# A change to a kernel

A Trainium2 kernel in raw Bass. Each change is traced through the code before it is run; then its result is given, and at the end why.

## The inputs

From the reference program:

~~~python
D_MODEL = 1024
BATCH = 1
SEQ = 256
DEPTH = 1
N_META = 16
CONV_W = D_MODEL // 2
CONV_GROUPS = 8
LRU_W = D_MODEL // 2
LRU_HEADS = 8
D_MIX = CONV_W + LRU_W
D_IN = 2 * CONV_W + 2 * LRU_W
CONV_K = 31
LRU_CONV_K = 4
RG_C = 8.0
N_EXPERTS = 32
TOP_K = 4
D_EXPERT = D_MODEL
SWIGLU_ALPHA = 1.702
SWIGLU_LIMIT = 7.0
NORM_EPS = 1e-6
LN_EPS = 1e-5
kernel_name = "hymba_conformer_rglru_moe_block"
_drawn_inputs = setup_inputs
def setup_inputs(seed: int = 0) -> dict:
    key = jax.random.key(seed)
    ks = jax.random.split(key, 24)
    f32 = jnp.float32
    L = DEPTH
    nrm = lambda k, shape, fan_in: jax.random.normal(k, shape, f32) * (fan_in ** -0.5)
    small = lambda k, shape, s=0.02: jax.random.normal(k, shape, f32) * s
    blk = LRU_W // LRU_HEADS
    u = jax.random.uniform(ks[14], (L, LRU_W), f32, 0.9, 0.999)
    a0 = u ** (1.0 / RG_C)
    lam = jnp.log(a0) - jnp.log1p(-a0)
    return {
        "x": jax.random.normal(ks[0], (BATCH, SEQ, D_MODEL), f32),
        "meta_tokens": jax.random.normal(ks[1], (N_META, D_MODEL), f32),
        "g_mix": 1.0 + small(ks[2], (L, D_MODEL)),
        "w_in": nrm(ks[3], (L, D_MODEL, D_IN), D_MODEL),
        "conv_dw_w": nrm(ks[4], (L, CONV_K, CONV_W), CONV_K),
        "conv_dw_b": small(ks[5], (L, CONV_W)),
        "conv_ln_g": 1.0 + small(ks[6], (L, CONV_W)),
        "conv_ln_b": small(ks[7], (L, CONV_W)),
        "lru_conv_w": nrm(ks[8], (L, LRU_CONV_K, LRU_W), LRU_CONV_K),
        "lru_conv_b": small(ks[9], (L, LRU_W)),
        "lru_wa": nrm(ks[10], (L, LRU_HEADS, blk, blk), blk),
        "lru_ba": small(ks[11], (L, LRU_W)),
        "lru_wx": nrm(ks[12], (L, LRU_HEADS, blk, blk), blk),
        "lru_bx": small(ks[13], (L, LRU_W)),
        "lru_lambda": lam,
        "w_out": nrm(ks[15], (L, D_MIX, D_MODEL), D_MIX),
        "g_ffn": 1.0 + small(ks[16], (L, D_MODEL)),
        "w_router": nrm(ks[17], (L, D_MODEL, N_EXPERTS), D_MODEL),
        "b_router": small(ks[18], (L, N_EXPERTS), 0.01),
        "w_gate_up": nrm(ks[19], (L, N_EXPERTS, D_MODEL, 2 * D_EXPERT), D_MODEL),
        "b_gate_up": small(ks[20], (L, N_EXPERTS, 2 * D_EXPERT)),
        "w_down": nrm(ks[21], (L, N_EXPERTS, D_EXPERT, D_MODEL), D_EXPERT),
        "b_down": small(ks[22], (L, N_EXPERTS, D_MODEL)),
        "g_final": 1.0 + small(ks[23], (D_MODEL,)),
    }
def setup_inputs(seed=0):
    import zlib
    import numpy as np
    out = dict(_drawn_inputs(seed))
    spreads = {}
    factors = {'lru_ba': 14.985, 'lru_bx': 10.75, 'b_gate_up': 5.563, 'b_down': 6.398, 'g_final': 8.45}
    for name, (base, spread) in spreads.items():
        noise = np.random.default_rng([zlib.crc32(name.encode()), seed]).standard_normal(out[name].shape)
        drawn = base * np.exp(spread * noise) if base else spread * noise
        out[name] = __import__('jax').numpy.asarray(drawn.astype(out[name].dtype))
    for name, factor in factors.items():
        out[name] = (out[name] * factor).astype(out[name].dtype)
    return out
~~~

## The kernel

This version passes the check below. Parts that the changes do not touch are left out, as marked.

~~~python
import concourse.bass as bass
from concourse import mybir
from concourse.alu_op_type import AluOpType as ALU
from contextlib import ExitStack
import numpy as np
f32 = mybir.dt.float32
bf16 = mybir.dt.bfloat16
i32 = mybir.dt.int32
ACT = mybir.ActivationFunctionType
AX = mybir.AxisListType
P = 128
D = 1024
KD = D // P
META = 16
SEQ = 256
# ... lines 16 to 18 left out
CC = CW // P
# ... lines 20 to 23 left out
NE = 32
TOPK = 4
F2 = 2 * D
SLOTS = 64
# ... lines 28 to 59 left out
def build(nc, x, meta, g_mix, w_in, cdw, cdb, clg, clb, lcw, lcb, lwa, lba, lwx, lbx, lam,
          w_out, g_ffn, w_router, b_router, w_gu, b_gu, w_dn, b_dn, g_final, const, out):
    ctx = ExitStack()
    with ctx:
        def sb(name, cols, dt=f32):
            return ctx.enter_context(nc.sbuf_tensor(name, [P, cols], dt))
        def sem(name):
            return ctx.enter_context(nc.semaphore(name))
        gu_ring = ctx.enter_context(nc.sbuf_tensor("gu_ring", [P, 2, KD, F2], f32))
        dn_ring = ctx.enter_context(nc.sbuf_tensor("dn_ring", [P, 2, KD, D], f32))
        xh = ctx.enter_context(nc.sbuf_tensor("xh", [P, TT, D], f32))
        reg3 = sb("reg3", KD * T)
        reg4 = sb("reg4", CC * 302 + T)
        bgu = sb("bgu", 512)
# ... lines 74 to 85 left out
        early = dn_ring[:, 0, :, :].rearrange("p k n -> p (k n)")
        xg = early[:, 0:KD * T].rearrange("p (k t) -> p k t", k=KD)
        rb = early[:, KD * T:(KD + 1) * T]
        gate0 = early[:, (KD + 1) * T:(KD + 2) * T]
        o = 4 * D
        uT = early[:, o:o + KD * T].rearrange("p (k t) -> p k t", k=KD)
        sq_scr = early[:, o:o + 2 * D]
        o += KD * T
        yc = early[:, o:o + CC * SEQ].rearrange("p (c t) -> p c t", c=CC)
        o += CC * SEQ
        lnr = early[:, o:o + SEQ]
        o += SEQ
        tri = early[:, o:o + P]
        scr = gu_ring[:, 0, 0:CC, :]
        rx = scr[:, :, 0:275]
        rg, lu, ltau, li, lr = (scr[:, :, 276 + T * i:276 + T * (i + 1)] for i in range(5))
        metah = gu_ring[0:META, 1, KD - 1, 0:D]
        vrow = gu_ring[0:NV, 1, KD - 2, 0:CW]
        grow = gu_ring[0:NG, 1, KD - 2, CW:CW + P]
        o = 0
        gpad = reg4[:, o:o + CC * 302].rearrange("p (c t) -> p c t", c=CC)
        o += CC * 302
        sig = reg4[:, o:o + T]
        lnsq = gpad[:, :, 0:SEQ]
        mixl = lnsq
        bdiag = xh[:, 0, :].rearrange("p (c n) -> p c n", c=2 * CC)
        dg = yc[:, 0, :].rearrange("p (t n) -> p t n", t=TT)
# ... lines 113 to 130 left out
        last_sigm = gu_ring[:, 1, 4, 0:512]
# ... lines 132 to 140 left out
        selb = small(SLOTS)
# ... lines 142 to 169 left out
        top32 = slice(3 * NE, P)
# ... lines 171 to 184 left out
        outb = gu_ring[:, 1, 2, :].rearrange("p (t d) -> p t d", t=TT)
        sqb = gu_ring[:, 1, 3, :].rearrange("p (t d) -> p t d", t=TT)
        pair = [ctx.enter_context(nc.psum_tensor(f"bank{i}", [P, 1024], f32)) for i in range(2)]
        bank = [pair[i // 2][:, 512 * (i % 2):512 * (i % 2) + 512] for i in range(4)]
        bank += [ctx.enter_context(nc.psum_tensor(f"bank{i}", [P, 512], f32)) for i in range(4, 8)]
        accb = [[bank[0], bank[1]], [bank[2], bank[3]]]
        gub = [bank[4], bank[5]]
# ... lines 192 to 200 left out
            return colv[:, c * NV + v:c * NV + v + 1]
        def gcol(k):
            return colv[:, CC * NV + k:CC * NV + k + 1]
        id_in, x_in, meta_in = sem("id_in"), [sem("x_in0"), sem("x_in1")], sem("meta_in")
        g_in, lam_in, vec_in, cst_in = sem("g_in"), sem("lam_in"), sem("vec_in"), sem("cst_in")
        tri_ok, selb_ok = sem("tri_ok"), sem("selb_ok")
        lruw_in, route_in, bgu_in = sem("lruw_in"), sem("route_in"), sem("bgu_in")
        win_in = [[sem(f"win_in{p}_{b}") for b in range(2)] for p in range(2 + (KD - 2) // 2)]
        wout_in = [sem(f"wout_in{j}") for j in range(4)]
        gu_in = [[sem(f"gu_in{s}_{j}") for j in range(GP)] for s in range(2)]
# ... lines 211 to 216 stand in the diff
        wout_used = sem("wout_used")
        dv = sem("dve_step")
        bd_zero, wr_ok = sem("bd_zero"), sem("wr_ok")
        set_ok, g_ps, g_ok, vecT, vec_ok = sem("set_ok"), sem("g_ps"), sem("g_ok"), sem("vecT"), sem("vec_ok")
        sq0_ok, ms_ok, rt_ok, dg_ok, rb_ps = sem("sq0_ok"), sem("ms_ok"), sem("rt_ok"), sem("dg_ok"), sem("rb_ps")
        xT_ps, xT_dve, xT_act, uT_ok = sem("xT_ps"), sem("xT_dve"), sem("xT_act"), sem("uT_ok")
        zg_ps, z_ps, zg_act, z_dve, zx_act, zr_act = (sem(n) for n in ("zg_ps", "z_ps", "zg_act", "z_dve", "zx_act", "zr_act"))
        tap_act, rx_zero = sem("tap_act"), sem("rx_zero")
        prod_act, sum_pool = sem("prod_act"), sem("sum_pool")
        sp_act, sp_pool = sem("sp_act"), sem("sp_pool")
        lu_ok, lg_ps, lg_act, lr_act, la_act = sem("lu_ok"), sem("lg_ps"), sem("lg_act"), sem("lr_act"), sem("la_act")
        sq_ok, rinv_ok = sem("sq_ok"), sem("rinv_ok")
        yc_ok, mean_ps, xc_ok, sq2_ok, var_ps = (sem(n) for n in ("yc_ok", "mean_ps", "xc_ok", "sq2_ok", "var_ps"))
        lns_ok, yn_ok = sem("lns_ok"), sem("yn_ok")
        mixc_ok, mixl_ok, h_ps, h_ok = sem("mixc_ok"), sem("mixl_ok"), sem("h_ps"), sem("h_ok")
        hsq_ok, lgp_ps, lgT_ok, lgn_ps = sem("hsq_ok"), sem("lgp_ps"), sem("lgT_ok"), sem("lgn_ps")
        rt2_ok, rinv2_ok, back_ps, xn_ok = sem("rt2_ok"), sem("rinv2_ok"), sem("back_ps"), sem("xn_ok")
        ex_in, ex_ok, mask_ok, pos_ps = sem("ex_in"), sem("ex_ok"), sem("mask_ok"), sem("pos_ps")
        x_dve, x_pe, fx_ok, q_ok = sem("x_dve"), sem("x_pe"), sem("fx_ok"), sem("q_ok")
        oh_ok, gath_ps, xg_ok = sem("oh_ok"), sem("gath_ps"), sem("xg_ok")
        xgc_ok, xgT_ps = sem("xgc_ok"), sem("xgT_ps")
        first_ps, first_ok, sqs_ok = sem("first_ps"), sem("first_ok"), sem("sqs_ok")
        glu_ok, gu_read, sg_ok, act_ok = sem("glu_ok"), sem("gu_read"), sem("sg_ok"), sem("act_ok")
        gT_ps, gT_ok, aT_ps, aT_ok = sem("gT_ps"), sem("gT_ok"), sem("aT_ps"), sem("aT_ok")
        y_ps, y_ok = sem("y_ps"), sem("y_ok")
        tail_in, gfin_in, fin_dve, fin_sq, fin_ev, bd_ps, ms3_ok, rt3_ok, inv3_ok, out_ok, out_act, out_done = (
            sem(n) for n in ("tail_in", "gfin_in", "fin_dve", "fin_sq", "fin_ev", "bd_ps", "ms3_ok", "rt3_ok", "inv3_ok",
                             "out_ok", "out_act", "out_done"))
# ... lines 245 to 251 stand in the diff
            return gu_v[e, :, PK * F2 * j:PK * F2 * (j + 1)]
        def gu_half(s, j):
            return gu_ring[:, s, 4 * j:4 * j + 4, :].rearrange("p k n -> p (k n)")
# ... lines 255 to 265 stand in the diff
            first = p - p % 2
            both = gu_ring[:, 0, first:first + 2, :].rearrange("p a f -> p (a f)").rearrange("p (k b n) -> p k b n", k=KD, b=2)
            return both[:, :, :, P * (p % 2):P * (p % 2 + 1)]
        def win_sem(p, b):
            return win_in[p if p < 2 else 1 + p // 2][b]
        vec_rows = [(V_CW, 16, cdw[0, 0:16, :]), (V_CW + 16, TAPS - 16, cdw[0, 16:TAPS, :]), (V_CB, 1, cdb), (V_LG, 1, clg), (V_LB, 1, clb), (V_LW, LTAPS, lcw[0]),
                    (V_LCB, 1, lcb), (V_BA, 1, lba), (V_BX, 1, lbx)]
        block = ctx.enter_context(nc.Block())
        @block.sync
        def _(sp):
            sp.dma_start(cst[:, C_ID:C_ID + P], const[:, C_ID:C_ID + P]).then_inc(id_in, 16)
# ... lines 277 to 282 left out
            def win_pair(p):
                both = gu_ring[:, 0, p:p + 2, :].rearrange("p a f -> p (a f)").rearrange("p (k b n) -> p k b n", k=KD, b=2)
                for b in (1, 0):
                    src = w_in_v[:, :, 2 * (p // CC) + b, p % CC:p % CC + 2, :].rearrange("p k c n -> p k (c n)")
                    sp.dma_start(both[:, :, b, :], src).then_inc(win_sem(p, b), 16)
            win_single(0)
            for r, n, src in vec_rows:
                sp.dma_start(vrow[r:r + n, :], src).then_inc(vec_in, 16)
# ... lines 291 to 299 left out
            for w, src in enumerate((lwa, lwx)):
                s4 = src[0].rearrange("(c h) i j -> h i c j", h=2)
                for h in range(2):
                    sp.dma_start(bdiag[64 * h:64 * h + 64, CC * w:CC * (w + 1), 64 * h:64 * h + 64], s4[h]).then_inc(lruw_in, 16)
            wout_load(1)
            first_load(0)
            sp.dma_start(wr, w_router[0].rearrange("(k p) e -> p k e", p=P)).then_inc(route_in, 16)
            sp.dma_start(brow, b_router[0].partition_broadcast(P)).then_inc(route_in, 16)
            sp.dma_start(gffn[:, :], g_ffn[0].rearrange("(p k) -> p k", p=P)).then_inc(route_in, 16)
            first_load(1)
            sp.dma_start(cst[:, P:], const[:, P:C_COLS]).then_inc(cst_in, 16)
# ... lines 311 to 320 stand in the diff
            first_load(3)
            for b in range(2):
                sp.dma_start(tails[64 + 32 * b:96 + 32 * b, :], b_dn[0, :, 512 * b:512 * b + 512]).then_inc(tail_in, 16)
            sp.dma_start(gfin_rows, g_final.rearrange("(b n) -> b n", b=2)).then_inc(gfin_in, 16)
            def gu_quarters(s, e, free):
                for j in range(GP):
                    sp.wait_ge(gu_used[s], free[j])
                    sp.dma_start(gu_slot(s, j), gu_rows(e, j)).then_inc(gu_in[s][j], 16)
            def gu_single_rows(e):
                for j in range(GP):
                    k = PK * j
                    if j == 0:
                        for b in range(2):
                            sp.wait_ge(row_used, b + 1)
                            sp.dma_start(half_row(gu_ring[:, 1, 0, :], b), half_row(gu_v[e, :, 0:F2], b)).then_inc(row_in[0], 16)
                    else:
                        sp.wait_ge(row_used, j + 2)
                        sp.dma_start(gu_ring[:, 1, k, :], gu_v[e, :, F2 * k:F2 * (k + 1)]).then_inc(row_in[j], 16)
                    sp.wait_ge(gu_used[1], j + 1)
                    sp.dma_start(gu_ring[:, 1, k + 1, :], gu_v[e, :, F2 * (k + 1):F2 * (k + 2)]).then_inc(gu_in[1][j], 16)
            def gu_part(s, e, free, j):
                sp.wait_ge(gu_used[s], free + j)
                sp.dma_start(gu_half(s, j), gu_half_rows(e, j)).then_inc(guh_in[s][j], 16)
            def gu_load(s, e, free):
                for j in range(2):
                    gu_part(s, e, free, j)
            def dn_load(s, e, done):
                sp.wait_ge(dn_used, done + 1)
# ... lines 349 to 354 stand in the diff
            sp.wait_ge(z_ps, 1)
            dn_piece(0, 1, 0, 4, dq_in[0][0])
            def second_load(j):
                sp.dma_start(gu_slot(0, j), gu_rows(1, j)).then_inc(gu_in[0][j], 16)
            sp.wait_ge(z_ps, CC + 2)
            second_load(2)
            sp.wait_ge(z_ps, KD)
            second_load(3)
            dn_piece(0, 1, 4, 6, dq_in[0][2])
            sp.wait_ge(mixl_ok, 2)
            second_load(0)
            sp.wait_ge(wout_used, 2)
            dn_piece(1, 0, 0, 4, dq_in[1][0])
            sp.wait_ge(tri_ok, 2)
# ... lines 369 to 380 left out
            dn_piece(1, 2, 2, 4, dq_in[1][1])
            sp.wait_ge(row_used, GP + 4)
            dn_piece(1, 2, 4, 6, dq_in[1][2])
            sp.wait_ge(y_ps, 1)
            dn_piece(1, 2, 6, 8, dq_in[1][3])
            gu_quarters(0, 3, (1, 2, 3, 4))
            dn_load(0, 3, 1)
            gu_quarters(1, 4, (5, 6, 7, 8))
            dn_load(1, 4, 2)
            gu_load(0, 5, 5)
# ... lines 391 to 399 stand in the diff
            sp.wait_ge(dn_used, NE - 2)
            dn_piece(0, NE - 1, 0, 1, dq_in[0][0])
            dn_piece(0, NE - 1, 1, 2, row_in[1])
            dn_piece(0, NE - 1, 2, 4, dq_in[0][1])
            sp.wait_ge(y_ps, NE - 2)
            dn_piece(0, NE - 1, 4, 6, dq_in[0][2])
            dn_piece(0, NE - 1, 6, 7, dq_in[0][3])
            dn_piece(0, NE - 1, 7, 8, row_in[2])
            sp.wait_ge(q_ok, 1)
            n_x = sp.value_load(qi[0:1, XCOLS:XCOLS + 1], min_val=0, max_val=XCOLS - 1)
            with sp.If(n_x > 0):
                with sp.Fori(0, n_x) as q:
                    e = sp.value_load(qi[0:1, bass.ds(q, 1)], min_val=0, max_val=NE - 1)
                    gu_load(0, e, q * 2 + (NE + 1))
                    dn_load(0, e, q + (NE - 1))
            for i, (t, b) in enumerate(((0, 0), (0, 1), (1, 1))):
                h = slice(512 * b, 512 * b + 512)
# ... lines 417 to 420 left out
        def _(pool):
            G = nc.gpsimd
            done = [0]
            def after(ins):
                done[0] += 1
                ins.then_inc(sp_pool, 1)
                pool.wait_ge(sp_pool, done[0])
            pool.wait_ge(lam_in, 16)
            after(G.tensor_scalar(spt[3], lamc, -1.0, 0.0, ALU.mult, ALU.max))
            after(G.tensor_scalar(spt[2], lamc, 0.0, None, ALU.max))
            after(G.tensor_tensor(spt[0], spt[3], spt[2], ALU.add))
            pool.wait_ge(xT_ps, KD)
            pool.wait_ge(dg_ok, 1)
            G.memset(bdiag[:, :, :], 0.0).then_inc(bd_zero, 1)
# ... lines 435 to 444 left out
            after(G.tensor_tensor(spt[1], spt[1], spt[2], ALU.mult))
            after(G.tensor_tensor(spt[2], spt[1], spt[1], ALU.mult))
            after(G.tensor_scalar(spt[0], spt[2], 1.0 / 17, None, ALU.mult))
            for d in (15, 13, 11, 9, 7, 5, 3):
                after(G.tensor_scalar(spt[0], spt[0], 1.0 / d, None, ALU.add))
                after(G.tensor_tensor(spt[0], spt[0], spt[2], ALU.mult))
            after(G.tensor_scalar(spt[0], spt[0], 2.0, 2.0, ALU.mult, ALU.add))
            after(G.tensor_tensor(spt[0], spt[0], spt[1], ALU.mult))
            after(G.tensor_tensor(spt[0], spt[0], spt[3], ALU.add))
            after(G.tensor_scalar(sp2, spt[0], 2.0, None, ALU.mult))
            assert done[0] == SP_DONE
            pool.wait_ge(vec_ok, 1)
            for b, half in ((V_BA, hba), (V_BX, hbx)):
                ins = G.tensor_scalar(half, colv[:, 0:CC * NV].rearrange("p (c n) -> p c n", c=CC)[:, :, b], 0.5, None, ALU.mult)
            ins.then_inc(vec_ok, 1)
            pool.wait_ge(route_in, 48)
            pool.wait_ge(g_ok, 1)
            for k in range(KD):
                ins = nc.gpsimd.tensor_scalar(wr[:, k, :], wr[:, k, :], gcol(KD + k), None, ALU.mult)
            ins.then_inc(wr_ok, 1)
            nc.gpsimd.memset(ones_b[:, :], 1.0).then_inc(tri_ok, 1)
            pool.wait_ge(cst_in, 32)
            nc.gpsimd.tensor_copy(tri_b[:, :], tri).then_inc(tri_ok, 1)
        @block.scalar
        def _(act):
            act.dma_start(metah, meta).then_inc(meta_in, 16)
            for r, row in enumerate((g_mix, g_ffn)):
                act.dma_start(grow[KD * r:KD * (r + 1), :], row[0].rearrange("(k n) -> k n", k=KD)).then_inc(g_in, 16)
            act.dma_start(lamc, lam[0].rearrange("(c p) -> p c", p=P), allow_slow_non_contiguous=True).then_inc(lam_in, 16)
            act.wait_ge(set_ok, 1)
            nc.scalar.activation(tiny[:, 38:39], one_col, ACT.Sqrt)
            act.wait_ge(meta_in, 16)
            nc.scalar.activation(early[0:META, 3 * D:4 * D], metah, ACT.Square, accum_out=ssq[0:META, 2:3]).then_inc(sq0_ok, 1)
            act.wait_ge(x_in[1], 16)
            nc.scalar.activation(sq_scr[:, D:2 * D], xh[:, 1, :], ACT.Square, accum_out=ssq[:, 1:2]).then_inc(sq0_ok, 1)
# ... lines 480 to 504 left out
            def first_tap(c, k, out):
                src = gpad[:, c, META + k:META + k + SEQ]
                if k:
                    nc.scalar.activation(out, src, ACT.Copy, scale=col(V_CW + k, c)).then_inc(tap_act, 1)
                else:
                    nc.scalar.activation(out, src, ACT.Identity, scale=col(V_CW, c), bias=col(V_CB, c)).then_inc(tap_act, 1)
# ... lines 511 to 580 left out
            nc.scalar.activation(std2, lgn[:, :, NE], ACT.Sqrt, scale=1.0 / D, bias=eps_col).then_inc(rt2_ok, 1)
            act.wait_ge(rinv2_ok, 1)
            for c in (slice(0, 2), slice(2, 4)):
# ... lines 584 to 594 left out
            def expert(n):
                act.wait_ge(glu_ok, n + 1)
                nc.scalar.activation(sigm, xglu, ACT.Sigmoid, scale=1.702).then_inc(sg_ok, 1)
                gather_copy(n + 1)
                act.wait_ge(gT_ps, n + 1)
                nc.scalar.activation(gT, gub[1][:, 0:SEQ], ACT.Copy).then_inc(gT_ok, 1)
                act.wait_ge(aT_ps, n + 1)
                nc.scalar.activation(actT, gub[0][:, :], ACT.Copy).then_inc(aT_ok, 1)
                act.wait_ge(y_ps, n + 1)
                nc.scalar.activation(yv, db[:, :], ACT.Copy).then_inc(y_ok, 1)
            expert(0)
            with act.Fori(1, NE - 2) as n:
                expert(n)
# ... lines 608 to 610 left out
            def gates_copy(n):
                act.wait_ge(gT_ps, n + 1)
                nc.scalar.activation(gT, gub[1][:, 0:SEQ], ACT.Copy).then_inc(gT_ok, 1)
            def act_copy(n):
                act.wait_ge(aT_ps, n + 1)
                nc.scalar.activation(actT, gub[0][:, :], ACT.Copy).then_inc(aT_ok, 1)
# ... lines 617 to 622 left out
            nc.scalar.activation(last_actT, gub[0][:, :], ACT.Copy).then_inc(aT_ok, 1)
            act.wait_ge(y_ps, NE - 1)
# ... lines 625 to 628 left out
            with act.If(n_x > 0):
                gather_copy(NE)
                with act.Fori(0, n_x) as q:
                    expert(q + NE)
# ... lines 633 to 635 left out
            def root(t):
                act.wait_ge(fin_sq, t + 1)
                nc.scalar.activation(rstd3[:, t:t + 1], ssq3[:, t:t + 1], ACT.Sqrt, scale=1.0 / D, bias=eps_col).then_inc(rt3_ok, 1)
# ... lines 639 to 650 left out
        def _(v):
# ... lines 652 to 672 left out
            V.tensor_tensor_reduce(out=sq_scr[:, 0:D], in0=xh[:, 0, :], in1=xh[:, 0, :], scale=1.0, scalar=0.0,
# ... lines 674 to 683 left out
            V.tensor_scalar(rstd, ssq, 1.0 / D, NEG_EPS, ALU.mult, ALU.add).then_inc(ms_ok, 1)
# ... lines 685 to 720 left out
            def taps(c, first, count):
                for k in range(first, first + count):
# ... lines 723 to 816 left out
            def select(n):
                V.tensor_scalar(selb, ones[:, 0:SLOTS], selt[:, bass.ds(n, 1)], None, ALU.mult).then_inc(selb_ok, 1)
# ... lines 819 to 846 left out
            c9 = slice(0, CAND)
# ... lines 848 to 874 left out
            def list_places():
                v.wait_ge(x_pe, 2)
                V.tensor_copy(fx[c9, 1:2], db[c9, 1:2]).then_inc(fx_ok, 1)
                for i in range(3):
                    r = slice(NE * i, NE * i + NE)
# ... lines 880 to 885 left out
            def expert(n, s, freed, between=None, more=True, sigm=sigm):
                if more:
                    one_hot(n + 1)
                for t in range(TT):
                    ins = V.tensor_scalar(wonehot[:, t, :].rearrange("p (h s) -> p h s", h=2), slot_no.unsqueeze(1).to_broadcast([P, 2, SLOTS]), post[:, t, bass.ds(n, 1)], gatet[:, t, bass.ds(n, 1)], ALU.is_equal, ALU.mult)
                ins.then_inc(oh_ok, 1)
                if between:
                    between()
                v.wait_ge(gu_used[s], freed)
                def half(a, b):
                    return a.rearrange("p (k q) -> p k q", k=4)[:, :, 64 * b:64 * b + 64]
                for b in range(2):
                    glu_v = gub[b][:, :].rearrange("p (q k two) -> p two k q", k=4, two=2)
                    ins = V.tensor_scalar(half(xglu, b), glu_v[:, 0], 7.0, None, ALU.min)
                ins.then_inc(glu_ok, 1)
                for b in range(2):
                    glu_v = gub[b][:, :].rearrange("p (q k two) -> p two k q", k=4, two=2)
                    ins = V.tensor_scalar(half(lin, b), glu_v[:, 1], 7.0, -7.0, ALU.min, ALU.max)
                ins.then_inc(gu_read, 1)
                v.wait_ge(gu_read, n + 1)
                v.wait_ge(glu_ok, n + 1)
                V.scalar_tensor_tensor(lin, lin, 1.0, xglu, ALU.add, ALU.mult).then_inc(dv, 1)
                v.wait_ge(dv, n + (base + 1))
                v.wait_ge(sg_ok, n + 1)
                V.tensor_tensor(actv, lin, sigm, ALU.mult).then_inc(act_ok, 1)
                if more:
                    select(n + 1)
                    gathered(n + 1)
# ... lines 914 to 917 left out
            def two_experts(g, **first):
                expert(g * 2, 1, freed_even(g), **first)
                expert(g * 2 + 1, 0, freed_odd(g))
            expert(0, 1, 4, between=over_64)
            expert(1, 0, 4)
# ... lines 923 to 932 left out
            def table_copies():
                v.wait_ge(x_pe, 4)
                for table, src in ((post, db), (gatet, tb)):
                    ins = V.tensor_copy(table[:, :, NE:], src[:, 0:TT * XCOLS].rearrange("p (t q) -> p t q", t=TT))
# ... lines 937 to 941 left out
            expert(LIST * 2, 1, freed_even(LIST), between=list_places)
            expert(LIST * 2 + 1, 0, freed_odd(LIST), between=list_copies)
            expert(LIST * 2 + 2, 1, freed_even(LIST + 1), between=table_copies)
            expert(LIST * 2 + 3, 0, freed_odd(LIST + 1), between=gain_copies)
# ... lines 946 to 948 left out
            expert(NE - 2, 1, freed_even(NE // 2 - 1))
            expert(NE - 1, 0, freed_odd(NE // 2 - 1), more=False, sigm=last_sigm)
            v.wait_ge(y_ps, NE)
# ... lines 952 to 954 left out
            with v.If(n_x > 0):
# ... lines 956 to 958 left out
                with v.Fori(0, n_x) as q:
                    expert(q + NE, 0, q * 2 + freed_odd(NE // 2))
            v.wait_ge(x_dve, 4)
            def gained(t, b):
                h = slice(512 * b, 512 * b + 512)
# ... lines 964 to 967 left out
            def finished(t, b):
                h = slice(512 * b, 512 * b + 512)
# ... lines 970 to 979 left out
        def _(pe):
            mm = nc.tensor.matmul
            def keep_busy(b, n):
                for _ in range(n):
                    mm(b[:, 0:P], ones[:, :], ones[:, :], start=True, stop=True)
# ... lines 985 to 1002 left out
            def spread_rstd():
                pe.wait_ge(dg_ok, 1)
                pe.wait_ge(xT_act, 6)
                mm(bank[3][:, 0:META], ones[0:META, :], dgm, start=True, stop=True)
                for t in range(TT):
                    ins = mm(bank[3][:, META + t * P:META + (t + 1) * P], ones[:, :], dg[:, t, :], start=False, stop=True, skip_group_check=True)
                ins.then_inc(rb_ps, 1)
            def z_half(p, b):
                pe.wait_ge(win_sem(p, b), 16)
                first = b
# ... lines 1013 to 1024 left out
                for k in range(KD):
                    if p == 0 and first:
# ... lines 1027 to 1032 left out
                    if p == 1 and first and k == 0:
                        pe.wait_ge(uT_ok, KD)
                    ins = mm(bank[2 * (p % 2) + b][:, t0:T], w[:, k, b, :], (uT if p else xg)[:, k, t0:], start=(k == 0), stop=(k == KD - 1))
                    if p == 0 and first and k == 4:
                        spread_rstd()
                if first:
# ... lines 1039 to 1041 left out
            def lru_gates(c):
# ... lines 1043 to 1047 left out
                mm(bank[6 - 2 * (c % 2)][:, 0:T], bdiag[:, c, :], lu[:, c, :], start=True, stop=True)
                mm(bank[7 - 2 * (c % 2)][:, 0:T], bdiag[:, CC + c, :], lu[:, c, :], start=True, stop=True).then_inc(lg_ps, 1)
            def out_proj(k, d):
                m = mixl[:, k - CC, :] if k >= CC else yc[:, k, :]
                return mm(hacc(d), dn_ring[:, 1, k, d * P:(d + 1) * P], m, start=(k == 0 and d < 4), stop=(k == KD - 1), skip_group_check=True)
            for p in range(KD):
# ... lines 1054 to 1060 left out
                if p == CC + 2:
                    pe.wait_ge(yc_ok, CC - 1)
                    mm(bank[4][:, 0:SEQ], ones[:, :], lnr, start=True, stop=True).then_inc(mean_ps, 1)
# ... lines 1064 to 1066 left out
                if p == CC + 2:
                    pe.wait_ge(sqs_ok, CC - 1)
                    mm(bank[5][:, 0:SEQ], ones[:, :], lnr, start=True, stop=True).then_inc(var_ps, 1)
# ... lines 1070 to 1087 left out
            def logits(i):
                pe.wait_ge(h_ok, 2 * i + 2)
                for j in range(2):
                    mm(bank[4][64 * j:64 * j + NE, 0:SEQ], wr[:, 2 * i + j, :], hT[:, 2 * i + j, :], start=(i == 0), stop=(i == 3))
                pe.wait_ge(hsq_ok, 2 * i + 2)
                for j in range(2):
                    ins = mm(bank[4][64 * j + NE:64 * j + 2 * NE, 0:SEQ], ones[:, 0:NE], hsq[:, 2 * i + j, :], start=(i == 0), stop=(i == 3))
                ins.then_inc(lgp_ps, 1)
            def turned_back(t, b, chunks=range(4)):
                for j in chunks:
                    d = 4 * b + j
                    ins = mm(accb[t][b][:, j * P:(j + 1) * P], hT[:, d, t * P:(t + 1) * P], ident, start=(j == 0), stop=True,
                             is_transpose=True, skip_group_check=True)
# ... lines 1101 to 1113 left out
            pe.wait_ge(lgT_ok, 1)
            for t in range(TT):
                ins = mm(lgn[:, t, :], lgT[:, t * P:(t + 1) * P], cst[:, C_SEL:C_SEL + NE + 1], start=(t == 0), stop=True, skip_group_check=True)
            ins.then_inc(lgn_ps, 1)
            turned_back(1, 0)
            turned_back(0, 1)
            turned_back(1, 1)
            def places(n, m):
                mm(bank[6][:, 0:n], tri_b[:, :], m[:, 0, 0:n], start=True, stop=True)
                mm(bank[6][:, n:2 * n], ones_b[:, :], m[:, 0, 0:n], start=False, stop=False, skip_group_check=True)
                mm(bank[6][:, n:2 * n], tri_b[:, :], m[:, 1, 0:n], start=False, stop=True, skip_group_check=True).then_inc(pos_ps, 1)
# ... lines 1125 to 1133 stand in the diff
                    for h in range(2):
                        ins = mm(tb[64 * h:64 * h + 64, :], onehot[:, t, :], xn[:, t, 512 * h:512 * h + 512],
                                 start=(t == 0), stop=(t == TT - 1))
                ins.then_inc(gath_ps, 1)
            def turn_gathered(n):
                pe.wait_ge(xgc_ok, n)
                for c in range(4):
                    ins = nc.tensor.transpose(tb[:, c * P:(c + 1) * P], xgn[:, c * P:(c + 1) * P], ident)
                ins.then_inc(xgT_ps, 1)
            def first_gather(i, halves=range(2)):
                for h in halves:
                    for t in range(TT):
                        ins = mm(first_part(i)[:, SLOTS * h:SLOTS * (h + 1)], xn[:, t, 512 * h + P * i:512 * h + P * (i + 1)],
                                 onehot[:, t, :], start=(h == 0 and t == 0), stop=True, skip_group_check=True)
                return ins
            def second_part():
                first_gather(1, (1,)).then_inc(first_ps, 1)
            def third_part():
                pe.wait_ge(xn_ok, 8)
                first_gather(2).then_inc(first_ps, 1)
            def fourth_part():
                pe.wait_ge(mask_ok, 2)
                places(NE, mask)
                first_gather(3).then_inc(xgT_ps, 1)
            def counts():
                for b in range(EXTRA):
                    for t in range(TT):
                        ins = mm(db[b * NE:(b + 1) * NE, 0:1], mask[:, t, :], ones_b[:, 0:1], start=(t == 0), stop=(t == TT - 1))
                ins.then_inc(x_pe, 1)
            pe.wait_ge(bgu_in, 64)
            pe.wait_ge(mask_ok, 1)
            pe.wait_ge(tri_ok, 2)
            places(1, mask0)
            bias(0)
            pe.wait_ge(xn_ok, 4)
            pe.wait_ge(oh_ok, 1)
            first_gather(0).then_inc(first_ps, 1)
            first_gather(1, (0,))
            c9 = slice(0, CAND)
            def combine(n, last=False, tiles=range(TT)):
                pe.wait_ge(y_ok, n + 1)
                for t in tiles:
                    for h in range(2):
                        ins = mm(accb[t][h][:, :], gT[64 * h:64 * h + 64, t * P:(t + 1) * P], yv[64 * h:64 * h + 64, :],
                                 start=False, stop=True, skip_group_check=True)
                        if last:
                            ins.then_inc(bd_ps, 1)
            def gate_up(n, s, loads, before, hooks=(), halves=False, freed=4, rows_out=False, rows_in=False):
# ... lines 1182 to 1187 left out
                for j in range(KD):
                    if before is None and j in (0, 2, 4):
                        pe.wait_ge(first_ok, j // 2 + 1)
                    if before is None and j == 6:
                        pe.wait_ge(xg_ok, 1)
                    if halves and j % 4 == 0:
                        pe.wait_ge(guh_in[s][j // 4], loads * 16)
                    if rows_in and j % PK == 0:
                        pe.wait_ge(row_in[j // PK], 16 if j else 32)
                    if not halves and j % PK == (PK - 1 if rows_in else 0):
                        pe.wait_ge(gu_in[s][j // PK], loads * 16)
# ... lines 1199 to 1205 stand in the diff
                    if j % freed == freed - 1:
                        ins.then_inc(gu_used[s], 1)
                    elif rows_out:
                        ins.then_inc(row_used, 1)
                    if j in hooks:
                        hooks[j]()
            def gates_turned(n):
                pe.wait_ge(gu_read, n + 1)
                for t in range(TT):
                    ins = nc.tensor.transpose(gub[1][:, t * P:(t + 1) * P], wonehot[:, t, :], ident)
                ins.then_inc(gT_ps, 1)
            def act_turned(n):
                pe.wait_ge(act_ok, n + 1)
                for c in range(4):
                    ins = nc.tensor.transpose(gub[0][:, c * P:(c + 1) * P], actv[:, c * P:(c + 1) * P], ident)
                ins.then_inc(aT_ps, 1)
            def down(n, s, loaded, first=False, hooks=(), a=actT, out=db):
                pe.wait_ge(aT_ok, n + 1)
                for k in range(KD):
                    if k in loaded:
                        pe.wait_ge(*loaded[k])
                    at = (k % 4) * P + (k // 4) * SLOTS
                    for h in range(2):
                        ins = mm(out[64 * h:64 * h + 64, :], a[:, at:at + SLOTS], dn_ring[:, s, k, 512 * h:512 * h + 512],
                                 start=(k == 0), stop=(k == KD - 1))
                    if k == 3:
                        ins.then_inc(dn_used, 1)
                    if first and k in (0, 1, 5):
                        ins.then_inc(row_used, 1)
                    if k in hooks:
                        hooks[k]()
                ins.then_inc(y_ps, 1)
            def dn_halves(s, loads):
                return {0: (dh_in[s][0], loads * 16), 4: (dh_in[s][1], loads * 16)}
            def expert_up(n, s, loads, before, hooks=(), before_turn=None, before_down=None, tiles=range(TT), **pieces):
                gate_up(n, s, loads, before, hooks, **pieces)
# ... lines 1242 to 1251 left out
            def expert(n, s, loads, before, loaded, down_with=None, **extra):
                expert_up(n, s, loads, before, **extra)
                down(n, s, loaded, **(down_with or {}))
            def list_places():
                pe.wait_ge(x_dve, 1)
                pe.wait_ge(y_ok, LIST * 2)
                mm(db[c9, 1:2], tri_b[c9, 0:CAND], fxb, start=True, stop=True).then_inc(x_pe, 1)
            def wait_list():
                pe.wait_ge(x_dve, 3)
            def add_b_down():
                pe.wait_ge(tail_in, 32)
                for t in range(TT):
                    for b in range(2):
                        r = slice(64 + 32 * b, 96 + 32 * b)
                        mm(accb[t][b][:, :], gateT[r, t * P:(t + 1) * P], tails[r, :],
                           start=False, stop=True, skip_group_check=True)
            def list_counts():
                pe.wait_ge(x_dve, 2)
                pe.wait_ge(y_ok, LIST * 2 + 1)
                for t in range(TT):
                    nc.tensor.transpose(tb[0:NE, t * P:(t + 1) * P], post[:, t, 0:NE], ident)
                    for r in (slice(64, 96), top32):
                        mm(tb[r, SEQ + t * P:SEQ + (t + 1) * P], gatet[:, t, 0:NE], ident, start=True, stop=True)
                mm(db[0:NE, 0:XCOLS], rr[:, 0:NE], sel96, start=True, stop=True)
                mm(db[top32, 0:XCOLS], rr[:, 0:NE], sel96, start=True, stop=True)
                mm(db[:, XCOLS:2 * XCOLS], rr, sel96, start=True, stop=True)
                mm(db[0:1, 2 * XCOLS:3 * XCOLS], cst[c9, C_EID:C_EID + 1], sel96, start=True, stop=True)
                mm(db[0:1, 3 * XCOLS:3 * XCOLS + 1], fx[c9, 0:1], ones[c9, 0:1], start=True, stop=True).then_inc(x_pe, 1)
            def list_tables():
                pe.wait_ge(y_ok, LIST * 2 + 2)
                for t in range(TT):
                    ts = slice(t * XCOLS, (t + 1) * XCOLS)
                    mm(db[:, ts], postT[:, t * P:(t + 1) * P], sel32, start=True, stop=False)
                    mm(db[:, ts], ones[c9, :], thr96, start=False, stop=True)
                    ins = mm(tb[:, ts], gateT[top32, t * P:(t + 1) * P], sel32b, start=True, stop=True)
                ins.then_inc(x_pe, 1)
                add_b_down()
            def wait_tables():
                pe.wait_ge(q_ok, 1)
            def gain_rows():
                pe.wait_ge(gfin_in, 16)
                pe.wait_ge(y_ok, LIST * 2 + 3)
                for b, out in ((0, db), (1, tb)):
                    ins = mm(out[:, :], ident[NE:NE + 2, NE + b:NE + b + 1].to_broadcast([2, P]), gfin_rows, start=True, stop=True)
                ins.then_inc(x_pe, 1)
# ... lines 1297 to 1304 stand in the diff
            expert(1, 0, 1, 0, quarters(0, (1, 0, 1, 1)), freed=PK)
            expert(2, 1, 2, 1, quarters(1, (3, 1, 2, 2)), freed=PK, rows_in=True)
            expert(3, 0, 2, 2, dn_halves(0, 1))
            mid = KD // 2
            expert(4, 1, 3, 3, dn_halves(1, 1), hooks={mid: list_places})
            expert(5, 0, 1, 4, dn_halves(0, 2), halves=True, hooks={mid: list_counts}, before_turn=wait_list)
            two_experts(LIST + 1, dict(hooks={mid: list_tables}, before_turn=wait_tables),
                        dict(hooks={mid: gain_rows}, before_turn=wait_gain))
            with pe.Fori(LIST + 2, NE // 2 - 1) as g:
                two_experts(g)
            def combine_29():
                combine(NE - 3, tiles=(0,))
            def turn_31():
                act_turned(NE - 1)
            def combine_30():
                combine(NE - 2)
                pe.wait_ge(oh_ok, 2 * NE)
# ... lines 1322 to 1328 stand in the diff
            with pe.If(n_x > 0):
                gather(NE, 2 * NE + 1)
# ... lines 1331 to 1337 stand in the diff
def kernel(**inputs):
    import numpy as _np
    import concourse.bacc as _bacc
    from concourse import mybir as _mybir
    from concourse.bass_utils import run_bass_kernel_spmd as _run
    nc = _bacc.Bacc("TRN2", target_bir_lowering=False, num_devices=1, dynamic_dma_scratch_size=1024)
    names = ["x", "meta_tokens", "g_mix", "w_in", "conv_dw_w", "conv_dw_b", "conv_ln_g", "conv_ln_b",
             "lru_conv_w", "lru_conv_b", "lru_wa", "lru_ba", "lru_wx", "lru_bx", "lru_lambda", "w_out",
             "g_ffn", "w_router", "b_router", "w_gate_up", "b_gate_up", "w_down", "b_down", "g_final"]
    arrays, args = {}, []
    for name in names + ["shape_constants"]:
# ... lines 1349 to 1351 left out
    out = nc.dram_tensor("out_0", (1, SEQ, D), _mybir.dt.float32, kind="ExternalOutput").ap()
# ... lines 1353 to 1355 left out
~~~

## The check

Each version is built for the chip and then run in the instruction-level simulator with its race detector on. The run must end, and the outputs must be finite and agree with the reference within bounds. A version can fail by a data race, a semaphore race, a deadlock, NaN or inf, wrong values, a read of memory that it has not written, or a refusal by the build. The simulator fills memory that was never written with NaN and refuses most reads of bytes that still belong to an earlier tile. The race detector takes semaphore waits and drains, with what follows from them, as order. Queue order serves between TensorE's matmuls and transposes, except in the row-tile case below; on another engine it does not order a compute instruction's write after an earlier compute instruction's read, whatever the distance. It also counts as data races, when nothing orders them, two engines on one PSUM bank and 32-partition quadrant, reads included; two matmuls from different row tiles of one tiling mode into one bank and quadrant; and two Pool instructions in which different Q7 cores both read or both write the same 16 partitions, the cores being counted from each operand's start partition. A wait on an engine's compute instruction covers its earlier compute instructions. Most reads of SBUF or PSUM bytes last written under another tensor's name are refused, padding included.

## Change 1, to the kernel above

~~~diff
--- before.py
+++ after.py
@@ -211,6 +211,7 @@
         guh_in = [[sem(f"guh_in{s}_{j}") for j in range(2)] for s in range(2)]
         dq_in = [[sem(f"dq_in{s}_{j}") for j in range(4)] for s in range(2)]
         dh_in = [[sem(f"dh_in{s}_{j}") for j in range(2)] for s in range(2)]
+        dw_in = [sem("dw_in0"), sem("dw_in1")]
         gu_used = [sem("gu_used0"), sem("gu_used1")]
         row_in, row_used = [sem(f"row_in{j}") for j in range(GP)], sem("row_used")
         dn_used = sem("dn_used")
@@ -245,7 +246,7 @@
         w_in_v = w_in[0].rearrange("(k p) (b c n) -> p k b c n", p=P, b=4, c=CC)
         w_out_v = w_out[0].rearrange("(k p) n -> p k n", p=P)
         gu_v = w_gu[0].rearrange("e (p k) n -> e p (k n)", p=P)
-        dn_v = w_dn[0].rearrange("e (h p k) n -> e h p (k n)", h=2, p=P)
+        dn_v = w_dn[0].rearrange("e (p k) n -> e p (k n)", p=P)
         def gu_slot(s, j):
             return gu_ring[:, s, PK * j:PK * (j + 1), :].rearrange("p k n -> p (k n)")
         def gu_rows(e, j):
@@ -255,11 +256,13 @@
         def gu_half_rows(e, j):
             return gu_v[e, :, 4 * F2 * j:4 * F2 * (j + 1)]
         def half_row(a, b):
-            return a.rearrange("p (h b n) -> p h b n", h=2, b=2)[:, :, b, :]
+            return a[:, 1024 * b:1024 * b + 1024]
+        def of_half(a, h):
+            return a.rearrange("p (q h r) -> p h q r", h=2, r=8)[:, h, :, :]
         def dn_slot(s, a, b):
             return dn_ring[:, s, a:b, :].rearrange("p k n -> p (k n)")
         def dn_rows(e, a, b):
-            return dn_v[e, a // 4, :, D * (a % 4):D * (a % 4 + b - a)]
+            return dn_v[e, :, D * a:D * b]
         def win_at(p):
             if p < 2:
                 return gu_ring[:, 0, p, :].rearrange("p (k b n) -> p k b n", k=KD, b=2)
@@ -311,10 +314,8 @@
             sp.dma_start(tri, const[:, C_TRI:]).then_inc(cst_in, 16)
             wout_load(2)
             first_load(2)
-            for b in range(2):
-                for h in range(2):
-                    r = slice(32 * (2 * b + h), 32 * (2 * b + h) + NE)
-                    sp.dma_start(bgu[r, :], b_gu[0, :, 1024 * h + 512 * b:1024 * h + 512 * b + 512]).then_inc(bgu_in, 16)
+            for i in range(4):
+                sp.dma_start(bgu[32 * i:32 * i + NE, :], b_gu[0, :, 512 * i:512 * i + 512]).then_inc(bgu_in, 16)
             wout_load(3)
             sp.wait_ge(xT_ps, KD)
             sp.wait_ge(vecT, 1)
@@ -349,6 +350,9 @@
                 sp.dma_start(dn_slot(s, 0, 4), dn_rows(e, 0, 4)).then_inc(dh_in[s][0], 16)
                 sp.wait_ge(y_ps, done + 1)
                 sp.dma_start(dn_slot(s, 4, 8), dn_rows(e, 4, 8)).then_inc(dh_in[s][1], 16)
+            def dn_whole(s, e, done):
+                sp.wait_ge(y_ps, done + 1)
+                sp.dma_start(dn_slot(s, 0, KD), dn_rows(e, 0, KD)).then_inc(dw_in[s], 16)
             def dn_piece(s, e, a, b, done):
                 sp.dma_start(dn_slot(s, a, b), dn_rows(e, a, b)).then_inc(done, 16)
             sp.wait_ge(z_dve, 1)
@@ -391,9 +395,9 @@
             dn_load(0, 5, 3)
             with sp.Fori(3, NE // 2 - 1) as g:
                 gu_load(1, g * 2, g * 2 + 3)
-                dn_load(1, g * 2, g * 2 - 2)
+                dn_whole(1, g * 2, g * 2 - 2)
                 gu_load(0, g * 2 + 1, g * 2 + 1)
-                dn_load(0, g * 2 + 1, g * 2 - 1)
+                dn_whole(0, g * 2 + 1, g * 2 - 1)
             gu_quarters(1, NE - 2, (NE + 1, NE + 1, NE + 2, NE + 2))
             gu_quarters(0, NE - 1, (NE - 1, NE - 1, NE, NE))
             dn_load(1, NE - 2, NE - 4)
@@ -1125,9 +1129,11 @@
             def bias(n):
                 pe.wait_ge(selb_ok, n + 1)
                 for b in range(2):
-                    for h in range(2):
-                        r = slice(32 * (2 * b + h), 32 * (2 * b + h) + NE)
-                        mm(gub[b][64 * h:64 * h + 64, :], selb[r, :], bgu[r, :], start=True, stop=False)
+                    for i in range(2):
+                        r = slice(32 * (2 * b + i), 32 * (2 * b + i) + NE)
+                        for h in range(2):
+                            mm(gub[b][64 * h:64 * h + 64, 256 * i:256 * i + 256], selb[r, :], of_half(bgu[r, :], h),
+                               start=(i == 0), stop=False, skip_group_check=True)
             def gather(n, after):
                 pe.wait_ge(oh_ok, after)
                 for t in range(TT):
@@ -1199,7 +1205,7 @@
                     for b in range(2):
                         for h in range(2):
                             ins = mm(gub[b][64 * h:64 * h + 64, :], xgT[:, j, :],
-                                     gu_ring[:, s, j, 1024 * h + 512 * b:1024 * h + 512 * b + 512],
+                                     of_half(gu_ring[:, s, j, 1024 * b:1024 * b + 1024], h),
                                      start=False, stop=(j == KD - 1))
                         if rows_out and j == 0 and b == 0:
                             ins.then_inc(row_used, 1)
@@ -1297,8 +1303,8 @@
             def wait_gain():
                 pe.wait_ge(x_dve, 4)
             def two_experts(g, first=None, then=None):
-                expert(g * 2, 1, g - 2, g * 2 - 1, dn_halves(1, g - 1), halves=True, **(first or {}))
-                expert(g * 2 + 1, 0, g - 1, g * 2, dn_halves(0, g), halves=True, **(then or {}))
+                expert(g * 2, 1, g - 2, g * 2 - 1, {0: (dw_in[1], (g - 2) * 16)}, halves=True, **(first or {}))
+                expert(g * 2 + 1, 0, g - 1, g * 2, {0: (dw_in[0], (g - 2) * 16)}, halves=True, **(then or {}))
             def quarters(s, counts):
                 return {2 * j: (dq_in[s][j], n * 16) for j, n in enumerate(counts) if n}
             expert(0, 1, 1, None, quarters(1, (1, 0, 1, 1)), freed=PK, rows_out=True, down_with=dict(first=True), hooks={0: second_part, 2: third_part, 4: fourth_part, 6: counts})
@@ -1322,7 +1328,7 @@
                 gates_turned(NE - 1)
             expert_up(NE - 2, 1, 4, NE - 3, hooks={5: combine_29}, tiles=(1,))
             gate_up(NE - 1, 0, 3, NE - 2)
-            down(NE - 2, 1, dn_halves(1, NE // 2 - 2), hooks={5: turn_31})
+            down(NE - 2, 1, dn_halves(1, 2), hooks={5: turn_31})
             down(NE - 1, 0, {0: (dq_in[0][0], 32), 1: (row_in[1], 32), 2: (dq_in[0][1], 16), 4: (dq_in[0][2], 32), 6: (dq_in[0][3], 32), 7: (row_in[2], 32)},
                  hooks={1: combine_30}, a=last_actT, out=tb)
             n_x = pe.value_load(qi[0:1, XCOLS:XCOLS + 1], min_val=0, max_val=XCOLS - 1)
@@ -1331,7 +1337,7 @@
                 turn_gathered(NE)
                 with pe.Fori(0, n_x) as q:
                     expert_up(q + NE, 0, q + (NE // 2 - 2), q + (NE - 1), halves=True)
-                    down(q + NE, 0, dn_halves(0, q + (NE // 2 - 1)))
+                    down(q + NE, 0, dn_halves(0, q + 3))
                     pe.wait_ge(y_ok, q + (NE + 1))
             pe.wait_ge(gT_ok, NE)
             combine(NE - 1, last=True)
~~~

### Trace

1. Hunks in order.
- H1: new semaphores `dw_in[0..1]`.
- H2: `dn_v` becomes `e p (k n)`, so the w_down row is 8p+k instead of 512h+4p+k.
- H3: `half_row` becomes contiguous columns 1024b..1024b+1023; new `of_half` view [p, q, 8]; `dn_rows` becomes a flat slice.
- H4: `bgu` quadrant i is loaded with columns 512i..512i+511, still 4 DMAs on `bgu_in`.
- H5: new `dn_whole`, one DMA into `dn_ring[:, s]` after `y_ps`, incrementing `dw_in[s]`.
- H6: the SP `Fori` uses `dn_whole`.
- H7: `bias` issues 8 matmuls into 256-column halves of `gub[b]`, with `start=(i == 0)`.
- H8: the `gate_up` moving operand goes through `of_half`.
- H9: `two_experts` waits on `dw_in`.
- H10, H11: `dh_in` counts become 2 and q+3.

2. Layout before the change. `gub[b]` partitions 64h+slot, column c holds gate_up column 1024h+512b+c. The reader `"p (q k two) -> p two k q", k=4` gives c = 8q+2k+two, so the feature is 512h+256b+4q+k, stored at column 128k+64b+q. With p = 64b+q the feature is 512h+4p+k. `down` uses `at = (k % 4) * P + (k // 4) * SLOTS`, so step k' = 4h+k multiplies feature 512h+4p+k, which matches the old `dn_v`.

3. Layout after the change. `of_half` of block b gives c = 8q+r mapped to column 1024b+16q+8h+r, with r = 2k+two. The feature is 512b+8q+4h+k = 8(64b+q)+k'. The new `dn_rows` puts row 8p+k' at partition p, ring row k', so the two agree. For b=1, q=63, h=1, k=3 the feature is 1023, at p=127, k'=7. The operand has 64×8 = 512 fp32 elements, one bank of output, with later steps 16 and 1 inside the partition row.

4. `half_row`. `gate_up` increments `row_used` after `j == 0 and b == 0`, and those matmuls now read columns 0..1023 of row 0. The SP waits `row_used >= b + 1` and overwrites columns 1024b..1024b+1023. Count 1 frees the first half, and count 2 (end of j=0) frees the second. Read range and refill range coincide on both sides, and `row_in[0]` still reaches 32.

5. Bias values. Quadrant 2b+i holds columns 1024b+512i+x, and `of_half` gives x = 16q'+8h+r for q' in 0..31, written to c = 256i+8q'+r, so q = 32i+q'. The column is 1024b+16q+8h+r, equal to step 3. All four quadrants of `bgu` are written under that name, and `pe.wait_ge(bgu_in, 64)` covers the four DMAs.

6. Written-bits in `bias`. For i=0, h=0 `start=True` clears bank `gub[b]` on quadrants 0-1 and writes columns 0..255, and h=1 does the same on quadrants 2-3. For i=1, `start=False` meets clear bits on columns 256..511 and overwrites. The Trainium skill page "PSUM — Partial Sum Buffer" names this idiom, first_mm on the first matmul with disjoint columns. The `gate_up` matmuls then accumulate on set bits everywhere, so the arithmetic is right.

7. Row tiles in `bias`. Each matmul has K = NE = 32 rows from partition 32·(2b+i) and M = 64, so all share one tiling mode. Does any bank and quadrant receive two row tiles without a wait?
- Before: (b0,h0) row tile 0 into bank 4 quadrants 0-1; (b0,h1) row tile 32 into bank 4 quadrants 2-3; (b1,h0) tile 64 into bank 5 quadrants 0-1; (b1,h1) tile 96 into bank 5 quadrants 2-3. Each bank and quadrant saw one row tile.
- After, b=0: i=0 sends tile 0 into bank 4 partitions 0..63 and 64..127, then i=1 sends tile 32 into bank 4 partitions 0..63 and 64..127.
- After, b=1: tiles 64 and 96 both write all quadrants of bank 5.

The only wait in `bias` is `pe.wait_ge(selb_ok, n + 1)`, placed before the loop and incremented by VectorE. No matmul in the loop carries `then_inc`, and no wait or drain stands between i=0 and i=1. The check states that queue order does not serve across row tiles and counts such a pair as a data race. The same skill page says software must synchronise different row tiles on one bank, and its rule is by bank and quadrant, not by address, so the disjoint columns give no cover. `skip_group_check=True` adds no wait. The i=1 write also depends on the i=0 clear having come first. This is a race in the first call, `bias(0)`, on every schedule.

8. `dw_in` counts. The SP loop runs g = 3..14, one increment of 16 per slot per trip, giving (g−2)·16: 16 at g=3, 96 at g=8, 192 at g=14. On PE `list_places` hooks expert 4 = `LIST * 2`, so LIST = 2, and `two_experts` runs g=3 and then `Fori(4, 15)`. It waits (g−2)·16, which matches. The load of trip g+1 waits `y_ps >= 2g+1`, which follows `down(2g)` and hence PE's wait of trip g, so only one increment can meet each wait.

9. Slot reuse in `dn_whole`. Expert 6 in slot 1 waits `y_ps >= 5`, incremented by the last matmul of `down(4)`, the previous reader of slot 1. Expert 7 waits `y_ps >= 6`, for expert 5. Expert 29 waits `y_ps >= 28`, for expert 27. A wait on the last matmul covers the earlier reads. For deadlock: the SP order is gu(6), dn(6), gu(7), dn(7), and the old `dn_load` already ended on the same `y_ps` value before the next `gu_load`, so no new cycle forms.

10. `dh_in` counts. Slot 1 is loaded for expert 4 (count 1) and for expert 30 by `dn_load(1, NE - 2, NE - 4)` (count 2), matching `dn_halves(1, 2)`. Slot 0 is loaded for experts 3 and 5, then extra q gives q+3. Expert 31 uses `dq_in` and `row_in`, unchanged.

11. Removed waits. The loop loses `sp.wait_ge(dn_used, done + 1)`. PE still increments `dn_used` at k == 3 of every `down`, and the SP next waits 29 and 30. The wait for 29 needs `down(28)`, and the increment to 30 comes in `down(29)`. The SP's last loop wait is `y_ps >= 28`, and `down(29)` needs only the load issued after it. `down(29)` also follows `gate_up(29)`, and nothing printed orders it after the SP wait for 29. In the old code the same wait followed the load of expert 29 in the same way, with the same increments, so the relation is unchanged by the diff.

12. Build legality. The new DMA moves 8×1024×4 = 32 KiB contiguous per partition on 128 partitions, the size of `gu_half`. No SBUF or PSUM is added. Two more semaphores join roughly 150; the core has 256, of which some are reserved. The matmul output of 256 fp32 columns stays inside one bank, at element-aligned starts.

13. Weighing. Layouts, written-bits and semaphore counts close. The fault of step 7 is certain and sits in `bias(0)`, before any expert and before any `dw_in` use. The forecast is a data race between matmuls of row tiles 0 and 32 in bank 4.

Verdict before the run: it fails with a data race (chance of passing: 6 in 100).

### Result

The version failed with a data race.

~~~text
PsumBankConflict: PSUM bank conflict (core 0): PE WRITE(bank4) and the earlier PE WRITE(bank4) both use PSUM bank 4, partitions 0-31, and nothing orders them: the earlier instruction is PE instruction #281 and engine PE is only synchronized with PE instructions through #265. PSUM collision: two Tensor Engine matmuls from different row tiles (stationary operands at SBUF partitions 0 and 32, tiling mode 32x64) write the same PSUM bank quadrant (partitions 0-63 and 0-63) without ordering. The PE array runs different row tiles of one tiling mode concurrently; on trn2 this is NRT error 1004 (PSUM_COLLISION) at 4 or more fp32 columns per matmul and silently wrong sums at 1-2 columns.
Prior Instruction I-2169 :  PE Matmult wait:S[selb_ok]>=1 out=[dt.float32@bank4_set:[[512, 64], [1, 256]]] in=[dt.float32@bgu_set:[[512, 32], [16, 32], [1, 8]], dt.float32@reg4_set+1264:[[1480, 32], [1, 64]]] start_tensor_calc=True stop_tensor_calc=False tile_size=(32, 64) tile_position=(0, 0) 
Current Instruction I-2171 :  PE Matmult out=[dt.float32@bank4_set+256:[[512, 64], [1, 256]]] in=[dt.float32@bgu_set+16384:[[512, 32], [16, 32], [1, 8]], dt.float32@reg4_set+48624:[[1480, 32], [1, 64]]] start_tensor_calc=False stop_tensor_calc=False tile_size=(32, 64) tile_position=(32, 0) 
~~~

## Trying a fix

Step 7 found this: #281 is the i=0, h=0 bias matmul, row tile 0, and the current instruction is its i=1 partner, row tile 32, on bank4 partitions 0-63. Splitting each `bgu` quadrant by h at load time restores one row tile per bank quadrant.

~~~diff
--- before.py
+++ after.py
@@ -315,6 +315,8 @@
             wout_load(2)
             first_load(2)
-            for i in range(4):
-                sp.dma_start(bgu[32 * i:32 * i + NE, :], b_gu[0, :, 512 * i:512 * i + 512]).then_inc(bgu_in, 16)
+            for b in range(2):
+                for h in range(2):
+                    r = slice(32 * (2 * b + h), 32 * (2 * b + h) + NE)
+                    sp.dma_start(bgu[r, :].rearrange("p (q r) -> p q r", r=8), of_half(b_gu[0, :, 1024 * b:1024 * b + 1024], h)).then_inc(bgu_in, 16)
             wout_load(3)
             sp.wait_ge(xT_ps, KD)
@@ -1130,9 +1132,7 @@
                 pe.wait_ge(selb_ok, n + 1)
                 for b in range(2):
-                    for i in range(2):
-                        r = slice(32 * (2 * b + i), 32 * (2 * b + i) + NE)
-                        for h in range(2):
-                            mm(gub[b][64 * h:64 * h + 64, 256 * i:256 * i + 256], selb[r, :], of_half(bgu[r, :], h),
-                               start=(i == 0), stop=False, skip_group_check=True)
+                    for h in range(2):
+                        r = slice(32 * (2 * b + h), 32 * (2 * b + h) + NE)
+                        mm(gub[b][64 * h:64 * h + 64, :], selb[r, :], bgu[r, :], start=True, stop=False)
             def gather(n, after):
                 pe.wait_ge(oh_ok, after)
~~~

Each pair of PSUM quadrants again receives one bias row tile. Bank column 8q+r holds gate_up column 1024b+16q+8h+r, as the `of_half` weights do, and `bgu_in` still reaches 64. The contiguous w_down rows and `dw_in` waits stay. The new risk is the strided bias DMA: 32 by 64 runs of 32 bytes, equal shapes on both sides, contiguous last dimension. A fault in the counts hidden by the early race is possible but looks unlikely. Chance of passing: 89 in 100.

The patched version passed the check.

The run confirms that one bias row tile per bank and quadrant clears the race, and it shows no second fault; the patched version was not run on a chip. The patch cures the fault and adds no wait. It gives up the contiguous 512-column bias rows of the change, whose four loads now run in 32-byte pieces, and keeps the flat w_down rows and `dn_whole`. A wait placed before the `i=1` matmuls of a bank, on a semaphore that its `i=0` matmuls raise, would also order the two row tiles; that was not run.

## Why change 1 failed

Row tiles of one tiling mode run concurrently, so queue order does not order their writes to one bank and quadrant; the check and the Trainium skill page "PSUM — Partial Sum Buffer" both say so. The page reports error 1004 at 4 or more fp32 columns; these matmuls write 256, so a chip would be harmed too (not run).

Before the change, each bank and quadrant took its bias from one row tile. Two row tiles still share each bank on different quadrants. The page measured the error per bank and quadrant but also quotes a vendor rule worded per bank; that case on a chip is not run.

The trace in hindsight. Step 7 decided it: it listed row tile against bank and quadrant before and after the change. The wait `selb_ok>=1` on I-2169 confirms the first call, `bias(0)`.

Step 8 inferred LIST = 2 from the hooks, since its definition is left out. Step 11 left the `dn_used` doubt to a comparison with the old code. A direct reason exists: `down(29)` raises the count to 30 after the increments that the wait for 29 counted, in order on the same engine, so the increment is safe even if it is not ordered after that wait.

The trace named no second fault. The patched version keeps `dn_whole`, the `dw_in` and `dh_in` counts, `half_row` and the `of_half` operand in `gate_up`, which bears out steps 3, 4 and 8 to 12 for the simulator only. The `q + 3` count of step 10 is tested only if the run took the `n_x > 0` branch, which is not shown.

To carry over. When a change regroups small-K matmuls whose operands start at partitions 0, 32, 64 or 96, list the row tile and the PSUM bank and quadrant of each one. Two row tiles of one tiling mode on one bank and quadrant need a semaphore wait or a drain to order them, even with disjoint columns.
